# A change to a kernel

A Trainium2 kernel in raw Bass. Each change is traced through the code before it is run; then its result is given, and at the end why.

## The inputs

From the reference program:

~~~python
D_MODEL = 1024
BATCH = 1
SEQ = 128
DEPTH = 2
DEC_BATCH = 1
DEC_SEQ = 256
PAST_LEN = 128
GRID_W = 64
N_MIXERS = 2
N_HYENA_LAYERS = (DEPTH + 1) // 2
N_ATTN_LAYERS = DEPTH // 2
SHORT_CONV = 3
FILTER_HIDDEN = 64
N_BANDS = 16
POS_EMB_DIM = 1 + 2 * N_BANDS
DECAY_TARGET = 1e-2
FAST_DECAY_PCT = 0.3
SLOW_DECAY_PCT = 1.5
N_HEADS = 16
HEAD_DIM = D_MODEL // N_HEADS
WIN_ROWS = 8
WIN_COLS = 16
Q_BLOCK = 128
N_GROUPS = 4
EXPERTS_PER_GROUP = 4
N_EXPERTS = N_GROUPS * EXPERTS_PER_GROUP
TOP_K = 2
D_EXPERT = 512
DEEPNORM_ALPHA = (2 * DEPTH) ** 0.25
DEEPNORM_BETA = (8 * DEPTH) ** -0.25
LN_EPS = 1e-5
kernel_name = 'hybrid_hyena_natten_hmoe_diffusion_step'
~~~

The reference program's inputs, by name, type and shape:

~~~text
x_prompt: float32 [1, 128, 1024]
x_sample: float32 [1, 256, 1024]
cache_k: float32 [1, 1, 16, 128, 64]
cache_v: float32 [1, 1, 16, 128, 64]
c: float32 [1, 1024]
c_ctx: float32 [1024]
w_ada: float32 [2, 1024, 6144]
b_ada: float32 [2, 6144]
ln_g: float32 [2, 2, 1024]
ln_b: float32 [2, 2, 1024]
hy_w_in: float32 [1, 1024, 3072]
hy_b_in: float32 [1, 3072]
hy_conv_w: float32 [1, 3, 3072]
hy_conv_b: float32 [1, 3072]
hy_f_w1: float32 [1, 33, 64]
hy_f_b1: float32 [1, 64]
hy_f_w2: float32 [1, 64, 64]
hy_f_b2: float32 [1, 64]
hy_f_w3: float32 [1, 64, 2048]
hy_f_freq: float32 [1, 64]
hy_decay: float32 [1, 2048]
hy_d: float32 [1, 1024]
hy_w_out: float32 [1, 1024, 1024]
hy_b_out: float32 [1, 1024]
na_w_qkv: float32 [1, 1024, 3072]
na_b_qkv: float32 [1, 3072]
na_rpb: float32 [1, 16, 15, 31]
na_w_out: float32 [1, 1024, 1024]
na_b_out: float32 [1, 1024]
moe_w_group: float32 [2, 1024, 4]
moe_b_group: float32 [2, 4]
moe_w_expert: float32 [2, 1024, 16]
moe_b_expert: float32 [2, 16]
moe_w_up: float32 [2, 16, 1024, 1024]
moe_w_down: float32 [2, 16, 512, 1024]
~~~

## The kernel

This version passes the check below. Parts that the changes do not touch are left out, as marked.

~~~python
import itertools
import math
from contextlib import ExitStack
import numpy as np
import concourse.bass as bass
from concourse import mybir
D = 1024
KT = D // 128
PROMPT, SAMPLE = 128, 256
TOK = PROMPT + SAMPLE
TT = TOK // 128
COND = [0, 1, 1]
DEPTH = 2
# ... lines 14 to 17 left out
EXPERTS, GROUPS, PER_GROUP = 16, 4, 4
FE = 512
SLOT_TOK = 32
MAX_NB = TOK // SLOT_TOK
TERMS, Y_STEPS = 3, 6
MAX_BLOCKS = 2 * TOK // SLOT_TOK + EXPERTS
# ... lines 24 to 28 left out
TOKENS_AT = [slice(1, 1 + PROMPT), *(slice(PROMPT + 2 + k, PROMPT + 2 + k + 255, 2) for k in range(2))]
# ... lines 30 to 36 left out
DOTS = [[4, 5, 6, 7, 8, 10], [4, 5, 6, 7, 8, 9, 10, 11]]
# ... lines 38 to 45 left out
def place_weights():
    free, held, last, loads = list(range(RING)), [], {}, {}
    for name in LOAD_ORDER:
        n = PIECES.get(name, 1)
        W_AT[name] = len(W_SLOT)
        if name.startswith("moe"):
# ... lines 52 to 69 left out
def ending(l):
    return [(f"out{l}_00", 1), (f"out{l}_01", 1), (f"out{l}_10", 1), (f"xf{l}_0", 2), (f"out{l}_11", 1), (f"logit{l}_0", 1), (f"tok{l}_0", 2),
            (f"out{l}_20", 1), (f"xf{l}_1", 2), (f"out{l}_21", 1), (f"logit{l}_1", 1), (f"tok{l}_1", 2),
            (f"gf{l}", 1), (f"xf{l}_2", 2), (f"logit{l}_2", 1), (f"tok{l}_2", 2), (f"rank{l}", 1)]
# ... lines 74 to 103 left out
V_BIN, V_CW, V_CB = 128, 152, 224
V_LNG, V_LNB = 248, 280
V_COLS = 312
# ... lines 107 to 116 stand in the diff
NO_ROW = 65536
MC_COLS = MC_BLOCK + 1
FIRST = 4
FIRST_USUAL = 2 * FIRST
NB_CUM, NB_ALL, NB_ID, NB_COLS = EXPERTS, 2 * EXPERTS, 2 * EXPERTS + 1, 3 * EXPERTS + 1
def shape_constants():
    def tables(L):
        w = 2 * np.pi * (np.arange(L) + 0.5) / (2 * L)
        a = np.outer(np.arange(L), w)
# ... lines 126 to 128 left out
    by_parity = np.concatenate([np.arange(0, SAMPLE, 2), np.arange(1, SAMPLE, 2)])
    mirrored = np.concatenate([np.arange(128), SAMPLE - 1 - np.arange(128)])
# ... lines 131 to 135 left out
    for L in (PROMPT, SAMPLE):
        pos = np.arange(L, dtype=np.float32)[by_parity if L == SAMPLE else slice(None), None]
# ... lines 138 to 145 left out
    cols[:, 3:6] = 1.0
    cols[0, 3] = cols[0, 4] = 0.0
    moe = np.zeros((128, MC_COLS), np.float32)
# ... lines 149 to 155 stand in the diff
    moe[:, MC_BLOCK] = np.arange(128) // SLOT_TOK + NO_ROW
    return {"k_dft": dft, "k_moe": moe}, feat, cols
def side_by_side(A, feat, cols):
# ... lines 159 to 169 left out
    rows = {f"k_ada{l}": np.ascontiguousarray(A["w_ada"][l][:, 512 * DOTS[l][0]:512 * DOTS[l][-1] + 512].T) for l in range(DEPTH)}
    rows = {n: in_pieces(r, 4) for n, r in rows.items()}
    conds = np.concatenate([A["c_ctx"].reshape(-1), A["c"].reshape(-1)])
    return {"k_first": np.ascontiguousarray(first, np.float32), "k_mlp": mlp, "k_cond": np.ascontiguousarray(conds, np.float32), **rows}
# ... lines 174 to 183 left out
def neighbour_bias(rpb):
    col = np.arange(GRID_W)
    start = np.clip(col - WIN_COLS // 2, 0, GRID_W - WIN_COLS)
    band = (col[None] >= start[:, None]) & (col[None] < start[:, None] + WIN_COLS)
    row = np.arange(ROWS)
# ... lines 189 to 195 left out
def build(nc, A, y_prompt, y_sample, new_k, new_v):
    f32, i32, b16 = mybir.dt.float32, mybir.dt.int32, mybir.dt.bfloat16
# ... lines 198 to 201 left out
    with ctx:
        origin = (nc.sbuf_base + 31) // 32 * 32
        def at(name, shape, offset, dt=f32):
            return nc.alloc_sbuf_tensor_at(name, shape, dt, offset=origin + offset)
        RA = RING * 16384
        RX0 = RA + 12288 + 12384
        RTOK = RX0 + 12384
        RK = RTOK + 12288
        RM = RK + 24576
# ... lines 211 to 228 left out
        oh_tok = at("oh_tok", [128, 2, TT, SLOT_TOK], RK + 3072)
        in_weight = at("in_weight", [128, 2 * TT, LIST], RK + 3840)
# ... lines 231 to 235 left out
        tok = at("tok", [128, TT, D], RTOK)
# ... lines 237 to 252 left out
        rows = at("rows", [128, 2, D], RK)
# ... lines 254 to 277 left out
        mc = at("mc", [128, MC_COLS], RM + 4416)
        nbase = at("nbase", [128, 2 * EXPERTS], RM + 2752)
# ... lines 280 to 285 left out
        NBi = at("NBi", [128, NB_COLS], RM + 3296, i32)
        idxf = at("idxf", [128, 2, TT], RM + 4096)
        pos = at("pos", [128, TT, 16], RM + 4160)
        wk = at("wk", [128, 2, TT], RM + 4352)
        xgT = at("xgT", [128, KT, SLOT_TOK], RM + 5888)
        group_row = [at(f"group_row{b}", [128, 256], RK + 6144 + 1024 * b) for b in range(2)]
        sa = at("sa", [128, 128], RM + 7936)
        he = at("he", [128, 128], RM + 8448)
        heT = at("heT", [128, 128], RM + 8960)
# ... lines 295 to 301 stand in the diff
        list_f = at("list_f", [128, LIST], RM + 15552)
        eye_alpha = at("eye_alpha", [128, 128], RM + 14848)
        oh2 = at("oh2", [128, 2, TT, SLOT_TOK], RM + 12416)
        pick_group = at("pick_group", [128, 2 * TT], RM + 13184)
        pick_slot = at("pick_slot", [128, 2 * TT], RM + 13248)
        in_group = at("in_group", [128, 2 * TT, LIST], RM + 13312)
# ... lines 308 to 332 left out
        ps = [ctx.enter_context(nc.psum_tensor(f"bank{i}", [128, 512], f32)) for i in range(8)]
# ... lines 334 to 356 left out
        ex_ready, ex_done, M_ready, nb_ready, idx_ready = (
            sem(n) for n in ("ex_ready", "ex_done", "M_ready", "nb_ready", "idx_ready"))
# ... lines 359 to 366 left out
            sem(n) for n in ("spread_ready", "spread_evac", "wk_ready", "acc_ready", "eye_ready", "eps_ready"))
        y_out, tile2_scaled, tile2_done = sem("y_out"), sem("tile2_scaled"), sem("tile2_done")
        token_rows = [nc.dram_tensor(f"token_rows{l}", [4 * TOK, D // 4], f32).ap() for l in range(DEPTH)]
# ... lines 370 to 376 stand in the diff
            return (total >> 1) * 2 + 1
        def bank_at(t, o):
            return ps[2 + o][:, 256 * t:256 * t + 256] if t < 2 else ps[6 + o // 2][:, 256 * (o % 2):256 * (o % 2) + 256]
        def bank_spans(t):
            if t < 2:
                return [(bank_at(t, o), slice(256 * o, 256 * o + 256)) for o in range(4)]
            return [(ps[6 + h][:, :], slice(512 * h, 512 * h + 512)) for h in range(2)]
# ... lines 384 to 401 left out
        def _(sp):
# ... lines 403 to 416 left out
            def count_groups(l, e):
                groups = sp.value_load(NBi[0:1, NB_CUM + 1 + e:NB_CUM + 2 + e], min_val=1, max_val=MAX_BLOCKS)
                groups_through[l][e] = whole_pairs(groups) if e == EXPERTS - 1 else groups
            def piece_used(l, i):
# ... lines 421 to 425 left out
                else:
                    sp.wait_ge(moe_sems[l]["up_ready"], groups_through[l][e])
            def wait_slot_free(i):
                j = W_PREV[i]
                if j is None:
                    return
                for l in range(DEPTH):
                    m = W_AT[f"moe{l}"]
# ... lines 434 to 454 left out
            def experts(l):
                up, down = A["k_up"][l], A["k_down"][l]
                first = W_AT[f"moe{l}"]
# ... lines 458 to 460 left out
                for i in range(MOE_W):
                    e, c = divmod(i, 3)
                    if i == RING + EXTRA:
                        sp.wait_ge(nb_ready, l + 1)
# ... lines 465 to 486 left out
                    elif slot == RING:
                        sp.wait_ge(group_ready, G_AT[f"tok{l}_2"] + 2)
                        sp.wait_ge(ln_done, TT * (2 * l + 1))
                        sp.wait_ge(S["rows_sent"], 1)
                    elif slot == RING + 3:
                        sp.wait_ge(S["rows_stored"], 48)
                        sp.wait_ge(S["gathered"], 1)
                    elif slot == RING + 4:
                        sp.wait_ge(S["x_added"], 1)
# ... lines 496 to 499 left out
            def rows_after_experts(l):
                piece_used(l, max(i for i in range(MOE_W) if W_SLOT[W_AT[f"moe{l}"] + i] == RING + 2))
                for src, r in ((A["ln_g"][l, 1], 1), (A["ln_b"][l, 1], 2)):
                    sp.dma_start(rows_moe[:, r, :], bass.AP(src.tensor, src.offset, [[0, 128], [1, D]])).then_inc(rows_moe_in, 16)
# ... lines 504 to 530 left out
            sp.dma_start(dabs[0:1, :], bass.AP(A["hy_decay"].tensor, A["hy_decay"].offset, [[0, 1], [1, 2 * D]])).then_inc(dabs_in, 16)
# ... lines 532 to 539 left out
            for name in LOAD_ORDER[LOAD_ORDER.index("in_0"):LOAD_ORDER.index("out0")]:
                load_named(name)
                if name == "in_0":
                    sp.dma_start(dft[:], A["k_dft"]).then_inc(dft_in, 16)
                    sp.wait_ge(group_ready, G_AT["decay3"] + 1)
                    sp.dma_start(skip[0:1, :], bass.AP(A["hy_d"].tensor, A["hy_d"].offset, [[D, 1], [1, D]])).then_inc(skip_in, 16)
# ... lines 546 to 556 left out
            for h in range(2):
                hs = slice(h * 512, (h + 1) * 512)
                sp.wait_ge(tile2_done, h + 1)
                sp.dma_start(y_sample[0, 128:256, hs], x[:, 2, hs]).then_inc(y_out, 16)
            for h in range(2):
                hs = slice(h * 512, (h + 1) * 512)
                sp.wait_ge(ln_done, 3 * TT + 1 + h)
                sp.dma_start(y_prompt[0, :, hs], x[:, 0, hs]).then_inc(y_out, 16)
            for h in range(2):
                hs = slice(h * 512, (h + 1) * 512)
# ... lines 567 to 570 left out
        def _(pool):
            def row_to_all(dst, src, n):
                return pool.dma_start(dst, bass.AP(src.tensor, src.offset, [[0, 128], [1, n]]))
# ... lines 574 to 585 left out
            def mirrored(r):
                hs = slice(0, 512)
# ... lines 588 to 592 left out
            for n in range(5):
                h, q = divmod(n, 3)
                hs = slice(h * 512, (h + 1) * 512)
# ... lines 596 to 602 left out
            def load_rows(l, bias):
                row_to_all(rows[:, 0, :], bias, D).then_inc(bv_in, 16)
                row_to_all(rows[:, 1, :], A["ln_g"][l, 0], D).then_inc(rows_in, 16)
            def load_beta(l):
                row_to_all(row_beta[:], A["ln_b"][l, 0], D).then_inc(rows_in, 16)
            def moe_side(l):
# ... lines 609 to 613 left out
                pool.dma_start(mc[:], A["k_moe"]).then_inc(moe_in, 16)
                pool.wait_ge(var_ready, TT * (2 * l + 1))
                nc.gpsimd.memset(yt[:], 0.0).then_inc(S["yt_ready"], 1)
                nc.gpsimd.memset(ohT[:], 0.0).then_inc(S["ohT_ready"], 1)
                for t in range(TT):
                    for h in range(2):
                        wait_evacuated(pool, G_AT[f"tok{l}_{t}"] + h)
                    pool.dma_start(token_rows[l][512 * t:512 * t + 512, :].rearrange("(p j) n -> p (j n)", j=4), tok[:, t, :]
                                   ).then_inc(S["rows_stored"], 16)
                nc.gpsimd.memset(spare[:], 0.0).then_inc(S["rows_sent"], 1)
                picked = idxf[:].rearrange("p k t -> p (k t)")
                hots, hots_tok = (a[:].rearrange("p k t s -> p (k t) s") for a in (oh2, oh_tok))
                picks_step = itertools.count(1)
                def picks_link(ins):
                    ins.then_inc(S["picks_step"], 1)
                    pool.wait_ge(S["picks_step"], next(picks_step))
# ... lines 630 to 632 left out
                pool.wait_ge(S["oh_ready"], 1)
                picks_link(g.tensor_scalar(pick_group[:], picked, 1.0 / SLOT_TOK, 0.5 / SLOT_TOK - 0.5, ALU.mult, ALU.add))
                picks_link(g.tensor_scalar_add(pick_group[:], pick_group[:], whole))
                picks_link(g.tensor_scalar_add(pick_group[:], pick_group[:], -whole))
                picks_link(g.tensor_scalar(pick_slot[:], pick_group[:], -float(SLOT_TOK), None, ALU.mult))
                g.tensor_tensor(pick_slot[:], pick_slot[:], picked, ALU.add).then_inc(S["picks_ready"], 1)
# ... lines 639 to 646 stand in the diff
                    nc.gpsimd.tensor_tensor(spare[:], cols[:, 0:1], cols[:, 0:1], ALU.mult)
                    nc.gpsimd.indirect_dma_start(
                        out=group_row[b][:, :], out_offset=None, in_=token_rows[l][:, :],
# ... lines 650 to 666 stand in the diff
            moe_side(0)
            pool.wait_ge(acc_ready, 1)
            row_to_all(bv[:], A["na_b_qkv"][:, 2 * D:3 * D], D).then_inc(bv_in, 16)
# ... lines 670 to 686 left out
            for h in range(2):
                hs = slice(h * 512, (h + 1) * 512)
# ... lines 689 to 693 left out
        def _(pe):
# ... lines 695 to 704 left out
            def mm(out, lhsT, rhs, first=True, last=True):
                return nc.tensor.matmul(out, lhsT, rhs, start=first, stop=last)
            def keep_busy(free_bank, n):
                for _ in range(n):
                    mm(free_bank[:, 0:128], ident[:], ident[:])
            def cond_rows_of(k):
# ... lines 711 to 715 left out
                for j in range(KT):
                    q = slice(32 * (j % 4), 32 * (j % 4) + 32)
                    last = mm(out[q, :], scond[:, j, :], w[:, j, :], j < 4, j >= 4)
                last.then_inc(group_ready, 1)
            def cond_sum_of(k):
# ... lines 721 to 723 left out
                for f in range(4):
                    last = mm(out[:, 2 * f:2 * f + 2], arow_at[l][:, n0 % 2, f * 128:(f + 1) * 128], cond_sum[:])
                last.then_inc(group_ready, 1)
            def gates(name, l, first_col, conds=(0, 1)):
                for c in conds:
                    for h in range(2):
                        g = G_AT[name] + 2 * (c - conds[0]) + h
                        out = bank(g)
                        for j in range(4):
                            col = mod[l][:, first_col + 4 * h + j, c:c + 1]
                            last = nc.tensor.transpose(out[:, j * 128:(j + 1) * 128], col.to_broadcast([128, 128]), ident[:])
                        last.then_inc(group_ready, 1)
            def transpose_tiles(name, src, count):
                for j in range(count):
# ... lines 738 to 757 left out
            mm(bank(G_AT["mlp0"])[0:FH, 0:TOK], fw1, feat).then_inc(group_ready, 1)
            pe.wait_ge(row_ready, 1)
            pe.wait_ge(ones_ready, 1)
            def spread_decay(c):
                mm(bank(G_AT[f"decay{c}"])[:, :], ones[:], dabs[0:1, 512 * c:512 * c + 512]).then_inc(group_ready, 1)
# ... lines 763 to 771 left out
            mm(bank(G_AT["mlp1"])[:, 0:TOK], fw2, mh1[:]).then_inc(group_ready, 1)
# ... lines 773 to 876 left out
            def project_out(l, src):
# ... lines 878 to 892 left out
                def logits(t):
                    out = bank(G_AT[f"logit{l}_{t}"])
                    for h in range(2):
                        wait_evacuated(pe, G_AT[f"xf{l}_{t}"] + h)
                        for k in range(4 * h, 4 * h + 4):
                            last = mm(out[:, 0:100].rearrange("p (a n) -> p a n", n=20), hT[:, k, t * 128:(t + 1) * 128],
                                      wr[:, k:k + 1, :].to_broadcast([128, 5, 20]), k == 0, k == KT - 1)
                    last.then_inc(group_ready, 1)
                def rows_of(t):
                    turn_tile(f"tok{l}_{t}", lambda j, t: hT[:, j, t * 128:(t + 1) * 128], t)
# ... lines 903 to 917 left out
                for c in range(2):
                    for h in range(2):
                        for o in range(4):
                            col = mod[l][:, 40 + 2 * o + h, c:c + 1]
                            last = mm(out[32 * o:32 * o + 32, 256 * c + 128 * h:256 * c + 128 * h + 128],
                                      col.to_broadcast([128, 32]), ident[:])
                last.then_inc(group_ready, 1)
                keep_busy(bank(G_AT[f"xf{l}_2"]), 4)
                turn(2)
                keep_busy(bank(G_AT[f"logit{l}_2"]), 4)
                logits(2)
                rows_of(2)
            def moe(l):
                S = moe_sems[l]
                def add_x(strips):
                    for o in strips:
                        mm(ps[2 + o][:, :].rearrange("p (t n) -> p t n", t=2), eye_alpha[:], x[:, 0:2, 256 * o:256 * o + 256], True, False)
                wait_evacuated(pe, G_AT[f"tok{l}_1"] + 1)
# ... lines 936 to 943 left out
                tri, ones = mc[:, MC_TRI:MC_TRI + 128], mc[:, MC_ONES:MC_ONES + 128]
                mm(out[:, 0:64], tri, Msel[:].rearrange("p t e -> p (t e)"), True, False)
                for u in range(TT):
                    last = mm(out[:, 16 * u + 16:64].rearrange("p (t e) -> p t e", e=16), ones,
                              Msel[:, u:u + 1, :].to_broadcast([128, TT - u, 16]), False, u == TT - 1)
                last.then_inc(group_ready, 1)
                wait_evacuated(pe, G_AT[f"logit{l}_2"])
                for h in range(2):
                    wait_evacuated(pe, G_AT[f"tok{l}_2"] + h)
                pe.wait_ge(ln_done, TT * 2 * l + 3)
                for h in range(2):
                    last = mm(ps[6 + h][:, :], eye_alpha[:], x[:, 2, 512 * h:512 * h + 512], True, False)
                last.then_inc(S["x_added"], 1)
                keep_busy(ps[0], 4)
                wait_all_evacuated(pe, G_AT[f"rank{l}"] + 1)
                first = W_AT[f"moe{l}"]
                def add_term(r, term, end=False):
                    for o in range(4):
                        t = ((2, 0, 1), (0, 1, 2))[o % 2][r]
                        last = mm(bank_at(t, o), ohT[32 * o:32 * o + 32, t, :], yt[32 * o:32 * o + 32, term, :], False,
# ... lines 964 to 974 left out
                def combine_last(total):
                    keep_busy(ps[0], 4)
                    for term in range(TERMS):
                        if term < TERMS - 1:
                            pe.wait_ge(S["y_step"], total * Y_STEPS + 2 * term + 4)
                        else:
                            pe.wait_ge(S["yt_ready"], total + 1)
                        if term > 0:
                            pe.wait_ge(S["combined"], total * 2 + 3 * term)
                        for r in range(TT):
                            if r == 2:
                                pe.wait_ge(S["combined"], total * 2 + 3 * term + 1)
                            last = add_term(r, term, True)
                            if term < TERMS - 1 or r == 0:
# ... lines 989 to 994 stand in the diff
                    nb_next = groups_of(e + 1) if e < EXPERTS - 1 else None
                    def wait_piece(c):
                        wait_weights(pe, i0 + c)
                    wup = [w_view(i0 + c, 4, 1024) for c in range(2)]
                    wd = w_view(i0 + 2, 4, 1024)
                    groups = (0, nb) if e < EXPERTS - 1 else (0, whole_pairs(base + nb) - base)
                    with pe.Fori(*groups) as b:
                        before, w1 = base + b, base + b + 1
                        pe.wait_ge(S["xgT_ready"], w1)
                        for k in range(KT):
# ... lines 1005 to 1007 left out
                            for q in range(4):
                                last = mm(ps[0][32 * q:32 * q + 32, 0:256].rearrange("s (g n) -> s g n", n=32),
                                          xgT[:, k, :], w[:, q, :, :], k == 0, k == KT - 1)
                        last.then_inc(S["up_ready"], 1)
                        pe.wait_ge(S["ohT_ready"], w1)
# ... lines 1013 to 1015 left out
                        for q in range(4):
                            if q % 2 == 0:
                                pe.wait_ge(S["heT_ready"], before * 2 + 1 + q // 2)
                            for o in range(4):
                                last = mm(ps[1][32 * o:32 * o + 32, 0:256], heT[:, 32 * q:32 * q + 32],
                                          wd[:, q, 256 * o:256 * o + 256], q == 0, q == 3)
# ... lines 1022 to 1032 stand in the diff
                        pe.wait_ge(S["xgT_ready"], 1)
                    last = nc.tensor.transpose(ps[n // 4][:, n % 4 * 128:(n % 4 + 1) * 128],
                                               idxf[:, n // TT, n % TT:n % TT + 1].to_broadcast([128, 128]), ident[:])
                    if n == 3 or n == 5:
                        last.then_inc(spread_ready, 1)
                pe.wait_ge(spread_evac, 2 * l + 1)
                keep_busy(ps[0], 5)
                pe.wait_ge(spread_evac, 2 * l + 2)
                pe.wait_ge(S["picks_ready"], 2)
                pe.wait_ge(S["hot_ready"], 3)
                for n in range(2 * TT):
                    for j in range(4):
                        mm(ps[1][32 * j:32 * j + 32, 256:256 + LIST], oh_tok[:, n // TT, n % TT, :], in_group[:, n, :],
                           n == 0, n == 2 * TT - 1)
                for c in range(2):
                    picks = [n for n in range(2 * TT) if COND[n % TT] == c]
                    at_ = 256 + LIST * (1 + c)
                    for n in picks:
                        for j in range(4):
# ... lines 1052 to 1063 stand in the diff
                total = whole_pairs(total)
                pe.wait_ge(S["ohT_ready"], total + 1)
                combine_last(total)
            project_out(0, yT)
            moe(0)
# ... lines 1069 to 1076 left out
            keep_busy(ps[6], 4)
            pe.wait_ge(norm_done, 2 * TT + 4)
            turn_tile("xm1_0", x_block, 0)
            def value_steps(h, t, ks):
                w = w_view(W_AT[f"qkv_{4 + h}"], 8, 512)
                out = ps[bank_of(G_AT[f"v_{h}{t}"])]
                for k in ks:
                    last = mm(out[:, :], hT[:, k, t * 128:(t + 1) * 128], w[:, k, :], k == 0, k == KT - 1)
# ... lines 1085 to 1099 left out
            for s in range(4):
# ... lines 1101 to 1103 left out
                for f in range(4):
# ... lines 1105 to 1109 left out
                    for k in range(KT):
                        last = mm(out[:, 0:TOK], w[:, k, f * 128:(f + 1) * 128], hT[:, k, :], k == 0, k == KT - 1)
# ... lines 1112 to 1120 left out
            def scores(u):
# ... lines 1122 to 1137 left out
                d = [slice(DH * i, DH * i + DH) for i in range(2)]
                q = [qT[d[i], j, t * 128:(t + 1) * 128] for i in range(2)]
                if t == 0:
                    for i in range(2):
                        last = mm(S[i][:, 0:PROMPT], q[i], kT[d[i], j, 0:PROMPT])
                else:
                    for i in range(2):
                        mm(S[i][:, 0:SAMPLE], q[i], kT[d[i], j, PROMPT:TOK])
                    for i in range(2):
                        last = mm(S[i][:, SAMPLE:SAMPLE + PAST], q[i], kctxT[d[i], j, :])
# ... lines 1148 to 1214 left out
        def _(act):
# ... lines 1216 to 1219 left out
            def cond_rows_copied(k):
# ... lines 1221 to 1223 left out
                nc.scalar.activation(arow_at[l][:, n0 % 2, :], ps[bank_of(g)][:, :], ACT.Copy).then_inc(evacuated[g % 8], 1)
            def cond_sum_copied(k):
# ... lines 1226 to 1228 left out
                nc.scalar.activation(mod[l][:, 4 * n0:4 * n0 + 4, :].rearrange("p f c -> p (f c)"), ps[bank_of(g)][:, 0:8],
                                     ACT.Copy).then_inc(evacuated[g % 8], 1)
# ... lines 1231 to 1253 left out
            def spectrum_copied(q, r, h, g):
                wait_group(act, g)
                nc.scalar.activation(K[:, q, r, h * 512:(h + 1) * 512], ps[bank_of(g)][:, :], ACT.Copy).then_inc(evacuated[g % 8], 1)
# ... lines 1257 to 1302 left out
            for n in range(6):
                g = G_AT["ut"] + n
                wait_group(act, g)
                nc.scalar.activation(tok[:, n // 2, (n % 2) * 512:(n % 2 + 1) * 512], ps[bank_of(g)][:, :], ACT.Copy
# ... lines 1307 to 1312 left out
            for n in range(4):
# ... lines 1314 to 1317 left out
                nc.scalar.activation(gate[:, n // 2, (n % 2) * 512:(n % 2 + 1) * 512], ps[bank_of(g)][:, :], ACT.Copy
# ... lines 1319 to 1325 left out
            def center_tile(n, t):
                act.wait_ge(mean_ready, norm_place(n, t))
                spans = [(x[:, t, hs], hs) for hs in (slice(0, 512), slice(512, 1024))] if n % 2 == 0 else bank_spans(t)
# ... lines 1329 to 1340 left out
            def rows_of(l, t):
                for h in range(2):
                    g = G_AT[f"tok{l}_{t}"] + h
                    wait_group(act, g)
                    nc.scalar.activation(tok[:, t, :].rearrange("a (j m p) -> a m j p", j=4, m=KT)[:, 4 * h:4 * h + 4, :, :],
                                         ps[bank_of(g)][:, :].rearrange("a (m j p) -> a m j p", m=4, j=4), ACT.Copy
                                         ).then_inc(evacuated[g % 8], 1)
            def moe(l):
# ... lines 1349 to 1359 left out
                nc.scalar.activation(gate_s[:].rearrange("p c n -> p (c n)"), ps[bank_of(g)][:, :], ACT.Copy).then_inc(evacuated[g % 8], 1)
                nc.scalar.activation(eye_alpha[:], ident[:], ACT.Copy, scale=ALPHA).then_inc(eye_ready, 1)
                rows_of(l, 1)
                rows_of(l, 2)
                act.wait_ge(ex_ready, l + 1)
                nc.scalar.activation(ex[:], ex[:], ACT.Exp).then_inc(ex_done, 1)
# ... lines 1366 to 1371 stand in the diff
                    nc.scalar.activation(everywhere[:, cols_of], ps[b][:, 0:cols_of.stop - cols_of.start], ACT.Copy).then_inc(spread_evac, 1)
                act.wait_ge(nb_ready, l + 1)
                total = act.value_load(NBi[0:1, NB_ALL:NB_ALL + 1], min_val=EXPERTS, max_val=MAX_BLOCKS)
                gated(0)
                with act.Fori(1, whole_pairs(total)) as g:
# ... lines 1377 to 1391 left out
                center_tile(2 * l + 1, 1)
                if l == 0:
                    act.wait_ge(mod_ready, 5)
                    modulate_upper("xm1_0", 1, 0, 8, 0)
                    modulate_upper("xm1_1", 1, 0, 8, 1)
                for b in range(2):
                    act.wait_ge(S[f"rows{b}_in"], ((total >> 1) + 1) * 16)
                nc.scalar.activation(sd[:, 1, 0:1], credit[:, 7:8], ACT.Copy).then_inc(rows_landed, 1)
            act.wait_ge(eps_ready, 1)
            act.wait_ge(mod_ready, 3)
            moe(0)
            condition_rows(1)
            for j in range(KT):
# ... lines 1405 to 1408 left out
            def values_out():
                for h in range(2):
                    wait_evacuated(act, G_AT[f"v_{h}0"])
                act.dma_start(new_v[0, 0].rearrange("h t d -> t h d"), tok[:, 0, :].rearrange("t (h d) -> t h d", d=DH)
                              ).then_inc(kv_out, 16)
            def keys_out():
                for h in range(2):
                    g = G_AT["kctx"] + h
                    wait_group(act, g)
                    nc.scalar.activation(kst[:, h * 512:(h + 1) * 512], ps[bank_of(g)][:, :], ACT.Copy).then_inc(evacuated[g % 8], 1)
# ... lines 1419 to 1422 left out
            def gates_copied(name, c):
                for h in range(2):
                    g = G_AT[name] + h
                    wait_group(act, g)
                    nc.scalar.activation(gate[:, c, h * 512:(h + 1) * 512], ps[bank_of(g)][:, :], ACT.Copy).then_inc(evacuated[g % 8], 1)
            units = TT * PAIRS
            def exponentials(u):
                for i in range(2):
                    m = slice(2 * u + i, 2 * u + i + 1)
# ... lines 1432 to 1441 left out
            def turned(u):
# ... lines 1443 to 1445 left out
                if u < PAIRS:
                    nc.scalar.activation(PT[:, u % 2, :, 0:128], ps[4][:, 0:256].rearrange("p (i n) -> p i n", i=2), ACT.Copy
                                         ).then_inc(pt_ready[0], 1)
                else:
                    nc.scalar.activation(PT[:, u % 2, 0, :], ps[4][:, 0:384], ACT.Copy).then_inc(pt_ready[0], 1)
# ... lines 1451 to 1468 left out
            moe(1)
            act.wait_ge(kv_out, 32)
        @block.vector
        def _(dve):
            v = nc.vector
            steps = [0]
            def link(ins):
                steps[0] += 1
                ins.then_inc(dve_step, 1)
                dve.wait_ge(dve_step, steps[0])
# ... lines 1479 to 1484 left out
            def cond_done(l, first, to, seg):
                if seg is not None:
                    wait_all_evacuated(dve, seg)
                link(v.tensor_tensor(mod[l][:, first:to, :], mod[l][:, first:to, :],
                                     VT[:, V_ADA + 48 * l + first:V_ADA + 48 * l + to].unsqueeze(2
                                     ).to_broadcast([128, to - first, 2]), ALU.add))
# ... lines 1491 to 1679 left out
            def residual(l):
# ... lines 1681 to 1687 left out
                def add_bias(t):
                    if t < 2:
                        link(v.tensor_tensor(flat, gate[:, t, :], rows[:, 0, :], ALU.mult))
                    link(v.scalar_tensor_tensor(out=x[:, t, :], in0=x[:, t, :], scalar=ALPHA, in1=flat, op0=ALU.mult, op1=ALU.add))
                def add_projection(t):
                    for h in range(OUT_W):
                        g = G_AT[f"out{l}_{t}{h}"]
                        hs = slice(h * 512, (h + 1) * 512)
# ... lines 1696 to 1703 left out
                for t in range(TT):
# ... lines 1705 to 1713 left out
                    affine_g(t, rows)
# ... lines 1715 to 1717 left out
            def first_of(dst, src, top):
                link(v.tensor_tensor(sc4[:], src, top.unsqueeze(2).to_broadcast([128, TT, 4]), ALU.is_equal))
                link(v.tensor_tensor(sc4[:], sc4[:], mc[:, MC_PREF:MC_PREF + 4].unsqueeze(1).to_broadcast([128, TT, 4]), ALU.mult))
                link(v.reduce_max(mx[:, 7, :], sc4[:], AX))
                link(v.tensor_tensor(dst, sc4[:], mx[:, 7, :].unsqueeze(2).to_broadcast([128, TT, 4]), ALU.is_equal))
            def moe(l):
# ... lines 1724 to 1730 left out
                link(v.tensor_tensor(pick, Lg[:, :, 4:20].rearrange("p t (g j) -> p t g j", g=4),
                                     ohg[:].unsqueeze(3).to_broadcast([128, TT, 4, 4]), ALU.mult))
# ... lines 1733 to 1738 left out
                for k, oh in enumerate((o1, o2)):
                    link(v.tensor_tensor(M12[:, k * TT:(k + 1) * TT, :].rearrange("p t (g j) -> p t g j", g=4),
                                         ohg[:].unsqueeze(3).to_broadcast([128, TT, 4, 4]),
                                         oh[:].unsqueeze(2).to_broadcast([128, TT, 4, 4]), ALU.mult))
                v.tensor_tensor(Msel[:, 0:TT, :], M12[:, 0:TT, :], M12[:, TT:2 * TT, :], ALU.add).then_inc(M_ready, 1)
                dve.wait_ge(M_ready, l + 1)
                link(v.tensor_tensor(ex[:, 0:12].rearrange("p (t g) -> p t g", t=TT), gl,
                                     mx[:, 0, :].unsqueeze(2).to_broadcast([128, TT, 4]), ALU.subtract))
# ... lines 1747 to 1757 left out
                link(v.tensor_scalar(nbase[:, 0:16], cnt, 1.0, 1.0 / SLOT_TOK, ALU.max, ALU.mult))
                link(v.tensor_scalar(nbase[:, 0:16], nbase[:, 0:16], 0.5 - 0.5 / SLOT_TOK, whole, ALU.add, ALU.add))
                link(v.tensor_scalar_add(nbase[:, 0:16], nbase[:, 0:16], -whole))
                link(v.tensor_tensor_scan(t96[:, 0, :], mc[:, MC_ONES:MC_ONES + 16], nbase[:, 0:16], 0.0, ALU.mult, ALU.add))
                link(v.tensor_tensor(nbase[:, 16:32], t96[:, 0, :], nbase[:, 0:16], ALU.subtract))
                v.scalar_tensor_tensor(out=pos[:], in0=nbase[:, 16:32].unsqueeze(1).to_broadcast([128, TT, 16]),
                                       scalar=float(SLOT_TOK), in1=rk, op0=ALU.mult, op1=ALU.add).then_inc(evacuated[g % 8], 1)
                wait_evacuated(dve, g)
                def picks():
                    link(v.tensor_tensor(t96[:].rearrange("p (k t) e -> p k (t e)", k=2), M12[:].rearrange("p (k t) e -> p k (t e)", k=2),
                                         pos[:].rearrange("p t e -> p (t e)").unsqueeze(1).to_broadcast([128, 2, 16 * TT]), ALU.mult))
                    return v.tensor_reduce(idxf[:].rearrange("p k t -> p (k t)"), t96[:], AX, ALU.add)
                link(picks())
                def slots_hot(slot):
                    return v.tensor_tensor(oh2[:].rearrange("p k t s -> p (k t) s"),
                                           mc[:, MC_IOTA:MC_IOTA + SLOT_TOK].unsqueeze(1).to_broadcast([128, 2 * TT, SLOT_TOK]),
# ... lines 1774 to 1781 stand in the diff
                iota, order = mc[:, MC_IOTA:MC_IOTA + EXPERTS], mc[:, MC_ORDER:MC_ORDER + EXPERTS]
                blocks = nbase[:, 0:16]
                link(v.scalar_tensor_tensor(out=order_key[:], in0=blocks, scalar=float(EXPERTS), in1=iota, op0=ALU.mult, op1=ALU.subtract))
                link(v.tensor_scalar(turn_sign[:], nbase[:, EXPERTS + FIRST:EXPERTS + FIRST + 1], FIRST_USUAL + 0.5, -2.0, ALU.is_gt, ALU.mult))
                link(v.scalar_tensor_tensor(out=order_key[:], in0=order_key[:], scalar=turn_sign[:], in1=order_key[:],
                                            op0=ALU.mult, op1=ALU.add))
                link(v.tensor_tensor(pairs[0][:, 0:late, 0:late], order_key[:, FIRST:].unsqueeze(1).to_broadcast([128, late, late]),
                                     order_key[:, FIRST:].unsqueeze(2).to_broadcast([128, late, late]), ALU.is_gt))
                link(v.tensor_reduce(order_rank[:, FIRST:], pairs[0][:, 0:late, 0:late], AX, ALU.add))
                link(v.tensor_scalar(order_rank[:, FIRST:], order_rank[:, FIRST:], 2.0, 0.5 - late, ALU.mult, ALU.add))
                v.tensor_copy(order_at[:, 0:FIRST], order[:, 0:FIRST])
                link(v.scalar_tensor_tensor(out=order_at[:, FIRST:], in0=order_rank[:, FIRST:], scalar=-1.0, in1=order_rank[:, FIRST:],
                                            op0=ALU.mult, op1=ALU.min))
                link(v.tensor_tensor(pairs[0][:], order_at[:].unsqueeze(1).to_broadcast(square),
                                     order_at[:].unsqueeze(2).to_broadcast(square), ALU.is_lt))
                link(v.tensor_tensor(pairs[1][:], pairs[0][:], blocks.unsqueeze(1).to_broadcast(square), ALU.mult))
                link(v.tensor_reduce(base_new[:], pairs[1][:], AX, ALU.add))
                link(v.tensor_tensor(base_new[:], base_new[:], nbase[:, 16:32], ALU.subtract))
                link(v.scalar_tensor_tensor(out=pos[:], in0=base_new[:].unsqueeze(1).to_broadcast([128, TT, 16]),
                                            scalar=float(SLOT_TOK), in1=pos[:], op0=ALU.mult, op1=ALU.add))
# ... lines 1802 to 1807 stand in the diff
                def arranged(at_, what):
                    link(v.tensor_tensor(pairs[1][:], pairs[0][:], what.unsqueeze(1).to_broadcast(square), ALU.mult))
                    link(v.tensor_reduce(nbs[:, at_:at_ + EXPERTS], pairs[1][:], AX, ALU.add))
                arranged(0, blocks)
                dve.wait_ge(S["picks_ready"], 1)
                slots_hot(pick_slot[:]).then_inc(S["hot_ready"], 1)
                v.tensor_tensor(in_group[:], mc[:, MC_IOTA:MC_IOTA + LIST].unsqueeze(1).to_broadcast([128, 2 * TT, LIST]),
                                pick_group[:].unsqueeze(2).to_broadcast([128, 2 * TT, LIST]), ALU.is_equal).then_inc(S["hot_ready"], 1)
                dve.wait_ge(S["hot_ready"], 2)
                dve.wait_ge(wk_ready, l + 1)
                v.tensor_tensor(in_weight[:], in_group[:], wk[:].rearrange("p k t -> p (k t)").unsqueeze(2).to_broadcast([128, 2 * TT, LIST]),
                                ALU.mult).then_inc(S["hot_ready"], 1)
                arranged(NB_ID, iota)
                link(v.tensor_tensor_scan(t96[:, 0, :], mc[:, MC_ONES:MC_ONES + 16], nbs[:, 0:16], 0.0, ALU.mult, ALU.add))
                link(v.tensor_copy(nbs[:, NB_ALL:NB_ALL + 1], t96[:, 0, 15:16]))
                link(v.tensor_tensor(nbs[:, NB_CUM:NB_CUM + EXPERTS], t96[:, 0, :], nbs[:, 0:16], ALU.subtract))
                v.tensor_copy(NBi[:], nbs[:]).then_inc(nb_ready, 1)
                dve.wait_ge(S["list_summed"], 1)
                link(v.tensor_scalar(list_f[:], ps[1][:, 256:256 + LIST], mc[:, MC_BLOCK:MC_BLOCK + 1], None, ALU.add))
                v.tensor_copy(list_i[:], list_f[:]).then_inc(S["list_ready"], 1)
                link(v.tensor_copy(slot_weight[:].rearrange("p c n -> p (c n)"), ps[1][:, 256 + LIST:256 + 3 * LIST]))
                v.tensor_copy(srow[:], mc[:, MC_ROW:MC_ROW + 1]).then_inc(S["srow_ready"], 1)
                v.memset(credit[:, 2:3], 0.0).then_inc(S["y_step"], Y_STEPS)
                dve.wait_ge(spread_evac, 2 * (l + 1))
                dve.wait_ge(nb_ready, l + 1)
                total = dve.value_load(NBi[0:1, NB_ALL:NB_ALL + 1], min_val=EXPERTS, max_val=MAX_BLOCKS)
                def half_gated(g, h):
                    cols_of = slice(64 * h, 64 * h + 64)
                    v.tensor_tensor(he[:, cols_of], sa[:, cols_of], ps[0][:, 128 + 64 * h:192 + 64 * h], ALU.mult).then_inc(S["he_ready"], 1)
                    dve.wait_ge(S["he_ready"], g * 2 + 1 + h)
                    v.transpose(heT[:, cols_of], he[:, cols_of]).then_inc(S["heT_ready"], 1)
                def group(g, b, count):
                    step = g * Y_STEPS + Y_STEPS
# ... lines 1841 to 1847 stand in the diff
                    weight = [slot_weight[:, c, bass.ds(g, 1)] for c in range(2)]
                    v.tensor_scalar(slot_gate[:], gate_s[:, 0, :], weight[0], None, ALU.mult).then_inc(S["y_step"], 1)
                    dve.wait_ge(S["combined"], g * 2 + 2)
                    dve.wait_ge(S["oh_first_ready"], g + 1)
                    v.scalar_tensor_tensor(out=ohT[:].rearrange("p t n -> p (t n)"), in0=pos_all[:, 1, :], scalar=srow[:],
                                           in1=oh_first[:], op0=ALU.is_equal, op1=ALU.add).then_inc(S["ohT_ready"], 1)
                    dve.wait_ge(S["y_step"], step + 1)
                    v.scalar_tensor_tensor(out=slot_gate[:], in0=gate_s[:, 1, :], scalar=weight[1], in1=slot_gate[:],
                                           op0=ALU.mult, op1=ALU.add).then_inc(S["y_step"], 1)
                    v.tensor_scalar_add(srow[:], srow[:], float(SLOT_TOK)).then_inc(S["srow_ready"], 1)
                    dve.wait_ge(S["y_ready"], g + 1)
                    dve.wait_ge(S["y_step"], step + 2)
                    v.tensor_tensor(yv[:], ps[1][:, 0:256], slot_gate[:], ALU.mult).then_inc(S["y_step"], 1)
                    dve.wait_ge(S["y_step"], step + 3)
                    v.tensor_copy(yt[:, 0, :], yv[:]).then_inc(S["y_step"], 1)
                    dve.wait_ge(S["y_step"], step + 4)
                    v.tensor_tensor(yv[:], yv[:], yt[:, 0, :], ALU.subtract).then_inc(S["y_step"], 1)
                    dve.wait_ge(S["y_step"], step + 5)
# ... lines 1866 to 1878 stand in the diff
                    for i, (src, _) in enumerate(spans):
                        link(v.bn_stats(st[:, t, i, :], src))
                        if t == 0 and i == 1:
                            center(2 * l + 1, 2)
# ... lines 1883 to 1889 left out
            moe(0)
# ... lines 1891 to 1894 left out
            def values(h, t):
                g = G_AT[f"v_{h}{t}"]
                hs = slice(h * 512, (h + 1) * 512)
                wait_group(dve, g)
                v.tensor_tensor(tok[:, t, hs], ps[bank_of(g)][:, :], bv[:, hs], ALU.add).then_inc(evacuated[g % 8], 1)
# ... lines 1900 to 2009 left out
~~~

## The check

Each version is built for the chip and then run in the instruction-level simulator with its race detector on. The run must end, and the outputs must be finite and agree with the reference within bounds. A version can fail by a data race, a semaphore race, a deadlock, NaN or inf, wrong values, a read of memory that it has not written, or a refusal by the build. The simulator fills memory that was never written with NaN and refuses most reads of bytes that still belong to an earlier tile.

## Change 1, to the kernel above

~~~diff
--- before.py
+++ after.py
@@ -107,10 +107,11 @@
 MLP_W1, MLP_W2, MLP_COL = TOK, TOK + FH, TOK + 3 * FH
 MLP_COLS = MLP_COL + 3
 DFT_COLS = 2048
+IOTA = 64
 MC_TRI, MC_ONES, MC_PREF = 0, 128, 256
 MC_IOTA = MC_PREF + 4
 LIST = MAX_BLOCKS + 4
-MC_ROW = MC_IOTA + LIST
+MC_ROW = MC_IOTA + IOTA
 MC_ORDER = MC_ROW + 1
 MC_TOK = MC_ORDER + EXPERTS
 MC_BLOCK = MC_TOK + 2 * TT
@@ -149,7 +150,7 @@
     moe[:, MC_TRI:MC_TRI + 128] = np.triu(np.ones((128, 128)), 1)
     moe[:, MC_ONES:MC_ONES + 128] = 1.0
     moe[:, MC_PREF:MC_PREF + 4] = [4, 3, 2, 1]
-    moe[:, MC_IOTA:MC_IOTA + LIST] = np.arange(LIST)
+    moe[:, MC_IOTA:MC_IOTA + IOTA] = np.arange(IOTA)
     moe[:, MC_ROW] = np.arange(128) % SLOT_TOK
     moe[:, MC_ORDER:MC_ORDER + EXPERTS] = np.arange(EXPERTS) - (EXPERTS - 0.5)
     moe[:, MC_TOK:MC_TOK + 2 * TT] = 4 * (128 * (np.arange(2 * TT) % TT)[None, :] + np.arange(128)[:, None]) - NO_ROW
@@ -295,7 +296,9 @@
         yv = at("yv", [128, 256], RM + 9472)
         yt = at("yt", [128, 3, 256], RM + 10496, b16)
         slot_weight = at("slot_weight", [128, 2, LIST], RM + 12032)
-        hot = at("hot", [128, TT, SLOT_TOK], RM + 12032)
+        hot = at("hot", [128, TT, 2 * SLOT_TOK], RM + 12032)
+        oh_early = at("oh_early", [128, 2, TT, 2 * SLOT_TOK], RM + 7936)
+        NBfix = at("NBfix", [128, FIRST], RM + 3808, i32)
         list_i = at("list_i", [128, LIST], RM + 15360, i32)
         rows_now = [at(f"rows_now{b}", [128, 1], RM + 15744 + 32 * b, i32) for b in range(2)]
         spare = at("spare", [128, 1], RM + 15808)
@@ -370,7 +373,7 @@
         moe_sems = []
         for l in range(DEPTH):
             moe_sems.append({n: sem(f"{n}{l}") for n in (
-                "oh_pair", "oh_ready", "gathered", "picks_ready", "list_summed", "list_ready", "hot_ready", "picks_step", "rows_named", "rows_stored", "x_added", "rows_sent", "rows_cleared", "rows0_in", "rows1_in", "xgT_ready", "up_ready", "sa_ready",
+                "oh_pair", "oh_ready", "gathered", "picks_ready", "list_summed", "list_ready", "hot_ready", "picks_step", "rows_named", "rows_stored", "x_added", "fixed_counted", "row1_copied", "rows_sent", "rows_cleared", "rows0_in", "rows1_in", "xgT_ready", "up_ready", "sa_ready",
                 "he_ready", "heT_ready", "y_ready", "y_step", "yt_ready", "oh_first_ready", "ohT_ready", "srow_ready", "combined")})
         block = ctx.enter_context(nc.Block())
         def whole_pairs(total):
@@ -639,8 +642,7 @@
                 pool.wait_ge(S["hot_ready"], 1)
                 g.tensor_tensor(hots_tok, hots, mc[:, MC_TOK:MC_TOK + 2 * TT].unsqueeze(2).to_broadcast([128, 2 * TT, SLOT_TOK]),
                                 ALU.mult).then_inc(S["picks_ready"], 1)
-                for b in range(2):
-                    nc.gpsimd.memset(group_row[b][:], 0.0).then_inc(S["rows_cleared"], 1)
+                nc.gpsimd.memset(group_row[0][:], 0.0).then_inc(S["rows_cleared"], 1)
                 def load_group(n, column, b):
                     nc.gpsimd.tensor_copy(rows_now[b][:], list_i[:, column]).then_inc(S["rows_named"], 1)
                     pool.wait_ge(S["rows_named"], n)
@@ -650,17 +652,16 @@
                         in_offset=bass.IndirectOffsetOnAxis(ap=rows_now[b][:, :], axis=0),
                         bounds_check=4 * TOK - 1, oob_is_err=False).then_inc(S[f"rows{b}_in"], 16)
                 pool.wait_ge(S["rows_stored"], 48)
-                pool.wait_ge(S["rows_cleared"], 2)
+                pool.wait_ge(S["rows_cleared"], 1)
                 pool.wait_ge(S["list_ready"], 1)
-                load_group(1, slice(1, 2), 1)
-                load_group(2, slice(2, 3), 0)
+                load_group(1, slice(2, 3), 0)
                 pool.wait_ge(nb_ready, l + 1)
                 pool.wait_ge(evacuated[G_AT[f"gf{l}"] % 8], G_AT[f"gf{l}"] // 8 + 1)
                 total = pool.value_load(NBi[0:1, NB_ALL:NB_ALL + 1], min_val=EXPERTS, max_val=MAX_BLOCKS)
                 with pool.Fori(0, total >> 1) as i:
                     for b in range(2):
                         pool.wait_ge(S["xgT_ready"], i * 2 + b + 2)
-                        load_group(i * 2 + b + 3, bass.ds(i * 2 + b + 3, 1), 1 - b)
+                        load_group(i * 2 + b + 2, bass.ds(i * 2 + b + 3, 1), 1 - b)
             pool.wait_ge(group_ready, G_AT["inv"] + KT)
             load_rows(0, A["hy_b_out"])
             load_beta(0)
@@ -989,6 +990,10 @@
                                 last.then_inc(S["combined"], 1)
                     last.then_inc(acc_ready, 1)
                 def groups_of(e):
+                    if e < FIRST:
+                        pe.wait_ge(S["fixed_counted"], 1)
+                        return pe.value_load(NBfix[0:1, e:e + 1], min_val=1, max_val=MAX_NB)
+                    pe.wait_ge(nb_ready, l + 1)
                     return pe.value_load(NBi[0:1, bass.ds(e, 1)], min_val=1, max_val=MAX_NB)
                 def expert(e, nb, base):
                     i0 = first + 3 * e
@@ -1022,11 +1027,13 @@
                         last.then_inc(S["y_ready"], 1)
                     return nb_next
                 pe.wait_ge(S["oh_ready"], 1)
-                for t in range(TT):
+                for b, t in itertools.product(range(2), range(TT)):
                     for j in range(4):
-                        last = mm(ps[1][32 * j:32 * j + 32, 0:256], hot[:, t, :], tok[:, t, 256 * j:256 * j + 256], t == 0, t == TT - 1)
+                        last = mm(ps[1][32 * j:32 * j + 32, 256 * b:256 * b + 256], hot[:, t, SLOT_TOK * b:SLOT_TOK * (b + 1)],
+                                  tok[:, t, 256 * j:256 * j + 256], t == 0, t == TT - 1)
                 last.then_inc(S["gathered"], 1)
-                keep_busy(ps[0], 11)
+                nb, total = groups_of(0), 0
+                keep_busy(ps[0], 3)
                 pe.wait_ge(idx_ready, l + 1)
                 for n in range(2 * TT):
                     if n == 4:
@@ -1052,12 +1059,6 @@
                             last = mm(ps[1][32 * j:32 * j + 32, at_:at_ + LIST], oh2[:, n // TT, n % TT, :], in_weight[:, n, :],
                                       n == picks[0], n == picks[-1])
                 last.then_inc(S["list_summed"], 1)
-                keep_busy(ps[0], 6)
-                pe.wait_ge(nb_ready, l + 1)
-                pe.wait_ge(S["srow_ready"], 1)
-                nb, total = groups_of(0), 0
-                pe.wait_ge(S["ohT_ready"], 1)
-                pe.wait_ge(S["list_ready"], 1)
                 for e in range(EXPERTS):
                     nb_next = expert(e, nb, total)
                     nb, total = nb_next, nb + total
@@ -1366,6 +1367,8 @@
                 def gated(g):
                     act.wait_ge(S["up_ready"], g + 1)
                     nc.scalar.activation(sa[:], ps[0][:, 0:128], ACT.Silu).then_inc(S["sa_ready"], 1)
+                act.wait_ge(S["gathered"], 1)
+                nc.scalar.activation(group_row[1][:], ps[1][:, 256:512], ACT.Copy).then_inc(S["row1_copied"], 1)
                 everywhere = pos_all[:].rearrange("p k t -> p (k t)")
                 for b, cols_of in enumerate((slice(0, 512), slice(512, 2 * TOK))):
                     act.wait_ge(spread_ready, 2 * l + b + 1)
@@ -1774,8 +1777,11 @@
                                            slot.unsqueeze(2).to_broadcast([128, 2 * TT, SLOT_TOK]), ALU.is_equal)
                 def turned(src):
                     v.transpose(xgT[:].rearrange("p m s -> p (m s)"), src).then_inc(S["xgT_ready"], 1)
-                link(slots_hot(idxf[:].rearrange("p k t -> p (k t)")))
-                v.tensor_tensor(hot[:], oh2[:, 0, :, :], oh2[:, 1, :, :], ALU.add).then_inc(S["oh_ready"], 1)
+                link(v.tensor_tensor(oh_early[:].rearrange("p k t s -> p (k t) s"),
+                                     mc[:, MC_IOTA:MC_IOTA + IOTA].unsqueeze(1).to_broadcast([128, 2 * TT, IOTA]),
+                                     idxf[:].rearrange("p k t -> p (k t)").unsqueeze(2).to_broadcast([128, 2 * TT, IOTA]), ALU.is_equal))
+                v.tensor_tensor(hot[:], oh_early[:, 0, :, :], oh_early[:, 1, :, :], ALU.add).then_inc(S["oh_ready"], 1)
+                v.tensor_copy(NBfix[:], nbase[:, 0:FIRST]).then_inc(S["fixed_counted"], 1)
                 dve.wait_ge(S["oh_ready"], 1)
                 late = EXPERTS - FIRST
                 square = [128, EXPERTS, EXPERTS]
@@ -1802,6 +1808,7 @@
                 picks().then_inc(idx_ready, 1)
                 dve.wait_ge(idx_ready, l + 1)
                 dve.wait_ge(S["gathered"], 1)
+                dve.wait_ge(S["row1_copied"], 1)
                 turned(ps[1][:, 0:256])
                 link(v.tensor_tensor(pairs[0][:], order_at[:].unsqueeze(1).to_broadcast(square),
                                      order.unsqueeze(2).to_broadcast(square), ALU.is_equal))
@@ -1841,7 +1848,8 @@
                     dve.wait_ge(S["sa_ready"], g + 1)
                     half_gated(g, 0)
                     half_gated(g, 1)
-                    dve.wait_ge(S[f"rows{b}_in"], count * 16)
+                    if count is not None:
+                        dve.wait_ge(S[f"rows{b}_in"], count * 16)
                     turned(group_row[b][:])
                     dve.wait_ge(S["srow_ready"], g + 1)
                     v.tensor_scalar(oh_first[:], pos_all[:, 0, :], srow[:], None, ALU.is_equal).then_inc(S["oh_first_ready"], 1)
@@ -1866,13 +1874,13 @@
                     v.tensor_copy(yt[:, 1, :], yv[:]).then_inc(S["y_step"], 1)
                     dve.wait_ge(S["y_step"], step + 6)
                     v.tensor_tensor(yt[:, 2, :], yv[:], yt[:, 1, :], ALU.subtract).then_inc(S["yt_ready"], 1)
-                group(0, 1, 1)
+                group(0, 1, None)
                 group(1, 0, 1)
                 with dve.Fori(1, total >> 1) as i:
-                    group(i * 2, 1, i + 1)
+                    group(i * 2, 1, i)
                     group(i * 2 + 1, 0, i + 1)
                 with dve.Fori(total >> 1, (total + 1) >> 1) as i:
-                    group(i * 2, 1, i + 1)
+                    group(i * 2, 1, i)
                 dve.wait_ge(acc_ready, l + 1)
                 for t in LAST_ORDER:
                     spans = bank_spans(t)
~~~

### Trace

1. Hunks in order.
 - Constants: `IOTA = 64` is new. `MC_ROW` moves from `MC_IOTA + LIST` to `MC_IOTA + IOTA`, so later `mc` columns shift.
 - Table: the iota in `k_moe` grows to 64 entries.
 - Allocations: `hot` doubles to [128, 3, 64]. `oh_early` is new at RM+7936, and `NBfix` (i32) is new at RM+3808.
 - Semaphores: `fixed_counted` and `row1_copied` are added per layer.
 - Pool: only `group_row[0]` is cleared and `rows_cleared` is awaited at 1. The load of column 1 into buffer 1 goes, and the loop's `n` drops by one.
 - PE: `groups_of` reads `NBfix` for e < 4. The gather fills ps[1] columns 0:512. Five waits or loads before the expert loop are removed or moved.
 - ACT: it copies ps[1][:, 256:512] to `group_row[1]`.
 - DVE: `oh_early` and `hot` are built from 64 iotas, `NBfix` is copied, `row1_copied` is awaited, and the `rows1_in` counts in `group` drop by one.

2. Sizes of `mc`. LIST = 24 + 16 + 4 = 44. MC_IOTA = 260, MC_ROW = 324, MC_ORDER = 325, MC_TOK = 341, MC_BLOCK = 347, MC_COLS = 348. That is 1392 bytes from RM+4416 to RM+5808, and `xgT` starts at RM+5888. Among the printed tiles it fits. The uses of `MC_IOTA` with `SLOT_TOK`, `LIST` and `EXPERTS` columns still lie inside 64.

3. Does the wider `hot` damage a neighbour? It is 768 bytes, RM+12032 to 12800, and `oh2` begins at 12416. `oh2` is next written by `slots_hot(pick_slot[:])` on DVE, which comes after `dve.wait_ge(S["gathered"], 1)`; the gather is the last reader of `hot`. The earlier `slots_hot(idxf...)` write is removed. `slot_weight`, also under `hot`, is written after `list_summed`. No overlap in time remains.

4. `oh_early` is 1536 bytes, RM+7936 to 9472, exactly over `sa`, `he` and `heT`; `yv` begins at 9472. Its only reader is the `hot` addition, after a `link`. `sa` is first written by `gated(0)`, which needs `up_ready`, and PE reaches that only after `oh_ready`. In layer 1 the earlier `heT` readers finished before `acc_ready`, on which DVE waited. `NBfix` takes 16 bytes at 3808; printed `NBi` ends at 3296 + 196 = 3492 and `idxf` starts at 4096. Tiles declared in left-out lines are not guessed at.

5. Is the gather of two blocks the right data? `idxf` at that point uses the unsorted bases. `order_at[:, 0:FIRST]` is -15.5 to -12.5, while later experts get -11.5 or more, so experts 0 to 3 keep their places. Every expert has at least one block, so block 1 belongs to expert 0 or 1. Slots 32 to 63 therefore keep their tokens after the sort, and `NBfix` from `nbase[:, 0:FIRST]` equals the arranged counts 0 to 3.

6. PSUM flags in ps[1]. For b = 0 the groups finish at t = 2 before b = 1 starts with t == 0. The Trainium skill's PSUM page says `first_mm` clears bits over the bank and quadrant but not data, so b = 0's finished sums stay. All four quadrants are written, so ACT's copy reads only written bytes.

7. Do ACT and DVE meet in ps[1]? ACT waits `gathered`; DVE waits `gathered` and then `row1_copied` before `turned(ps[1][:, 0:256])`. PE next writes ps[1] after `hot_ready` 3, which DVE raises after `row1_copied`, and after `xgT_ready` 1. The bank is handed on in order.

8. Removed PE waits. `list_ready` protected the DVE reads of ps[1] at 256 and above. The first down projection waits `heT_ready`, which DVE raises in `group`, after the linked reads into `list_f` and `slot_weight`. `ohT_ready` is awaited in the loop as `w1`. `nb_ready` moves into `groups_of(e)` for e >= 4. `srow_ready` guarded nothing PE reads. `spread_evac` 2l+2 still guards ps[0].

9. Can the new waits cycle at the start of the phase? ACT's `gathered` comes after `rows_of(l, 2)` and the exponential, which are what PE and DVE need. `fixed_counted` is raised directly after `oh_ready`. Nothing here needs a later ACT instruction, so this stretch runs.

10. Pool's trips. The first load is n = 1, column 2, buffer 0. At i = 0: b = 0 gives n = 2, column 3, buffer 1 after `xgT_ready` 2, when block 1 has been turned; b = 1 gives n = 3, column 4, buffer 0 after 3. At a middle i = 5: n = 12, column 13, buffer 1; n = 13, column 14, buffer 0. `rows_named` matches n each time. DVE's `group(i * 2, 1, i)` at i = 1 needs `rows1_in` 16, which the column 3 load supplies. These counts agree.

11. Final counts, with T = total. `rows0_in` receives 1 + (T >> 1) increments of 16. `rows1_in` receives T >> 1 of them, since its preload `load_group(1, slice(1, 2), 1)` is gone and ACT's copy raises `row1_copied` instead. Does any other reader use the old total? ACT's tail, unchanged, says `for b in range(2): act.wait_ge(S[f"rows{b}_in"], ((total >> 1) + 1) * 16)`. With T = 24 this asks `rows1_in` for 13 * 16 = 208, while the loop gives 12 * 16 = 192. With T = 25 it is again 208 against 192.

12. Can something else supply the missing 16? The semaphores are per layer, so layer 1 adds nothing to layer 0's. The only printed increment is in `load_group`, and the Pool part through the loop's end is entirely shown. `total` in ACT is the same `NB_ALL` value that Pool loads; the lines of ACT's group loop are left out, but the printed wait plainly matched the old counts exactly (1 + (T >> 1) each). For b = 1 the threshold is now one load too high for every T, so ACT stops in `moe(0)`, never raises `rows_landed`, and never reaches `condition_rows(1)` or the attention work that others await.

13. Weighing. Aliasing by tiles in left-out declarations is only possible. The shortfall on `rows1_in` is certain on every schedule and occurs in layer 0, after the expert groups. The printed orders before it close. The forecast is a hang: ACT waits for ever on `rows1_in`.

Verdict before the run: it deadlocks (chance of passing: 3 in 100).

### Result

The version deadlocked.

~~~text
DeadlockException: Deadlock detected!
simulate(): machine quiescent with 65 timeline(s) still parked — deadlock:
  core 0 I-10242: parked on SemWait { wait: SyncWait { sync_type: semaphore, id: 134, ant_name: Some("sb_ready"), wait_mode: sem_ge_imm, wait_value: Some(2), wait_reg: None }, receive_overhead_ns: 11 }
  core 0 I-1524: parked on SemWait { wait: SyncWait { sync_type: semaphore, id: 139, ant_name: Some("rows_landed"), wait_mode: sem_ge_imm, wait_value: Some(1), wait_reg: None }, receive_overhead_ns: 35 }
[cut]
~~~

## Trying a fix

Steps 11 and 12 found it. I-1524 is parked on `rows_landed` at 1, which ACT raises only after its unchanged tail wait. For b = 1 that wait must ask one load fewer. The message is cut; `sb_ready` at 2 is likely downstream.

~~~diff
--- before.py
+++ after.py
@@ -1399,5 +1399,5 @@
                     modulate_upper("xm1_1", 1, 0, 8, 1)
                 for b in range(2):
-                    act.wait_ge(S[f"rows{b}_in"], ((total >> 1) + 1) * 16)
+                    act.wait_ge(S[f"rows{b}_in"], ((total >> 1) + 1 - b) * 16)
                 nc.scalar.activation(sd[:, 1, 0:1], credit[:, 7:8], ACT.Copy).then_inc(rows_landed, 1)
             act.wait_ge(eps_ready, 1)
~~~

The tail now asks `rows0_in` for (T >> 1) + 1 loads and `rows1_in` for T >> 1, exactly what Pool issues, so ACT reaches `rows_landed` and all loads have still landed before it. The DVE counts already fit. The hang may have hidden another fault: `oh_early`, `hot` or `NBfix` could overlap a tile in left-out lines, or layer 1 could show a race. The printed orders make a pass more likely. Chance of passing: 87 in 100.

The patched version passed the check.

The patched version passed, so with the tail wait corrected no second fault stopped the run; it was not run on a chip. The patch cures the fault: the wait still covers every load that Pool issues into each buffer. It gives up no part of the change and no overlap, and no other printed wait needs mending. The link from `sb_ready` to this stop rested on left-out lines, and the try called it likely.

## Why change 1 failed

The rule comes from the code: a `wait_ge` passes only if the increments reach its value, so a wait for all of a semaphore's increments must follow their number. Before the change, the preload `load_group(1, slice(1, 2), 1)` gave buffer 1 the one load beyond the loop's that the tail wait asks for. A chip would be harmed too: no other printed instruction increments `rows1_in`, so the wait could never end.

The trace in hindsight. The forecast was right. Step 11 decided it, by counting both row semaphores to the end and setting them against ACT's unchanged tail; 13 * 16 = 208 and 12 * 16 = 192 hold on recount. Step 12 closed the escape with the per-layer semaphores. Step 7 is wrong on one point: PE's next writes of ps[1] are the transposes at n = 4 and 5, which wait for `xgT_ready` 1 and come before the wait on `hot_ready` 3; DVE raises `xgT_ready` after `row1_copied`, so the conclusion stands. Step 8 credits `list_ready` with too much: it is raised before the read into `slot_weight`, which the removed `srow_ready` wait covered; `heT_ready` follows both reads, so that conclusion stands too. Step 8 also names the wrong count for ps[0]: ACT's copy out of ps[0] raises `spread_evac` to 2l+1, on which PE waits before `keep_busy(ps[0], 5)`, and 2l+2 adds the copy out of ps[1]; both waits remain. Steps 2 and 4 left tiles in left-out declarations open; the patched version keeps those placements and passed, so the check found no fault in them. Step 12 calls the Pool part entirely shown, but `moe_side` has left-out lines before its wait on `oh_ready`; only from that wait on is it shown, and the pass with one load fewer asked of `rows1_in` fits the printed count. Step 12's account of what waits after ACT rested partly on left-out lines, and the parked `rows_landed` wait bears out that part.

To carry over. When a change takes away an increment of a semaphore, as here where a copy that signals another semaphore replaces a DMA load, recount the old semaphore's final value and compare it with every wait on it, including end-of-phase waits on engines the change does not otherwise touch there.
